# Re-timing the merged schedule: tile preparation, mixer and weight loads moved against the expert-row stream

A Trainium2 kernel in raw Bass, reviewed for correctness before it was run.

## The reference

~~~python
import math
import jax
import jax.numpy as jnp
from jax import lax
import numpy as np
D_MODEL = 1024
BATCH = 1
SEQ = 1024
DEPTH = 1
DEC_BATCH = 8
DEC_SEQ = 1
PAST_LEN = 8192
PAGE_SIZE = 128
GLA_HEADS = 4
GLA_DV = D_MODEL // GLA_HEADS
GLA_DK = GLA_DV // 2
GLA_GATE_RANK = 16
GLA_TAU = 16.0
GLA_QK = GLA_HEADS * GLA_DK
GLA_V = GLA_HEADS * GLA_DV
ML_HEADS = 4
ML_DH = D_MODEL // ML_HEADS
ML_W = ML_HEADS * ML_DH
CONV_W = 4
CHUNK = 64
PEER_HEADS = 8
PEER_DQ = 256
N_KEYS = 128
N_EXPERTS = N_KEYS * N_KEYS
PEER_TOPK = 16
TOKEN_BLOCK = 256
EPS = 1e-6
SPLITS = (GLA_QK, GLA_QK, GLA_V, GLA_V, GLA_GATE_RANK,
          ML_W, ML_W, ML_W, ML_HEADS, ML_HEADS, ML_W,
          D_MODEL, D_MODEL)
N_IN = (2 * GLA_QK + 2 * GLA_V + GLA_GATE_RANK + 4 * ML_W + 2 * ML_HEADS + 2 * D_MODEL)
kernel_name = "gla_mlstm_peer_hybrid_step"
def _rmsnorm(x, g):
    xf = x.astype(jnp.float32)
    y = xf * lax.rsqrt(jnp.mean(xf * xf, axis=-1, keepdims=True) + EPS)
    return (y * g.astype(jnp.float32)).astype(x.dtype)
def _headnorm(x, g, n_heads):
    shp = x.shape
    xf = x.astype(jnp.float32).reshape(shp[:-1] + (n_heads, shp[-1] // n_heads))
    y = xf * lax.rsqrt(jnp.mean(xf * xf, axis=-1, keepdims=True) + EPS)
    return y.reshape(shp) * g.astype(jnp.float32)
def _chunk_len(t):
    return CHUNK if t % CHUNK == 0 else t
def _to_chunks(x, n, l):
    b = x.shape[0]
    x = x.reshape((b, n, l) + x.shape[2:])
    return jnp.moveaxis(x, [1, 3], [0, 2])
def _from_chunks(o):
    o = jnp.moveaxis(o, [0, 2], [1, 3])
    return o.reshape((o.shape[0], o.shape[1] * o.shape[2]) + o.shape[3:])
def _gla(q, k, v, log_a, s0):
    t = q.shape[1]
    l = _chunk_len(t)
    n = t // l
    f32 = jnp.float32
    qc = _to_chunks(q.astype(f32), n, l)
    kc = _to_chunks(k.astype(f32), n, l)
    vc = _to_chunks(v.astype(f32), n, l)
    ac = _to_chunks(log_a.astype(f32), n, l)
    mask = jnp.tril(jnp.ones((l, l), dtype=bool))
    def step(s, inp):
        qb, kb, vb, ab = inp
        bc = jnp.cumsum(ab, axis=2)
        diff = bc[:, :, :, None, :] - bc[:, :, None, :, :]
        dec = jnp.exp(jnp.where(mask[:, :, None], diff, -jnp.inf))
        att = jnp.einsum('bhld,bhsd,bhlsd->bhls', qb, kb, dec)
        o = (jnp.einsum('bhld,bhdv->bhlv', qb * jnp.exp(bc), s)
             + jnp.einsum('bhls,bhsv->bhlv', att, vb))
        b_last = bc[:, :, -1, :]
        s = (s * jnp.exp(b_last)[..., None]
             + jnp.einsum('bhsd,bhsv->bhdv', kb * jnp.exp(b_last[:, :, None, :] - bc), vb))
        return s, o
    s, o = lax.scan(step, s0.astype(f32), (qc, kc, vc, ac))
    return _from_chunks(o), s
def _mlstm(q, k, v, i_pre, f_pre, c0, n0, m0):
    t = q.shape[1]
    l = _chunk_len(t)
    n = t // l
    f32 = jnp.float32
    qc = _to_chunks(q.astype(f32), n, l)
    kc = _to_chunks(k.astype(f32), n, l)
    vc = _to_chunks(v.astype(f32), n, l)
    lic = _to_chunks(i_pre.astype(f32), n, l)
    lfc = _to_chunks(jax.nn.log_sigmoid(f_pre.astype(f32)), n, l)
    mask = jnp.tril(jnp.ones((l, l), dtype=bool))
    def step(carry, inp):
        c, nv, m = carry
        qb, kb, vb, lib, lfb = inp
        b = jnp.cumsum(lfb, axis=-1)
        a_inter = b + m[..., None]
        dmat = jnp.where(mask, b[..., :, None] - b[..., None, :] + lib[..., None, :], -jnp.inf)
        m_t = jnp.maximum(a_inter, jnp.max(dmat, axis=-1))
        w_inter = jnp.exp(a_inter - m_t)
        s = jnp.einsum('bhld,bhsd->bhls', qb, kb) * jnp.exp(dmat - m_t[..., None])
        num = (w_inter[..., None] * jnp.einsum('bhld,bhdv->bhlv', qb, c)
               + jnp.einsum('bhls,bhsv->bhlv', s, vb))
        den = w_inter * jnp.einsum('bhld,bhd->bhl', qb, nv) + jnp.sum(s, axis=-1)
        h = num / jnp.maximum(jnp.abs(den), jnp.exp(-m_t))[..., None]
        b_last = b[..., -1]
        g_s = b_last[..., None] - b + lib
        m_new = jnp.maximum(b_last + m, jnp.max(g_s, axis=-1))
        f_c = jnp.exp(b_last + m - m_new)
        w_s = jnp.exp(g_s - m_new[..., None])
        c = f_c[..., None, None] * c + jnp.einsum('bhs,bhsd,bhsv->bhdv', w_s, kb, vb)
        nv = f_c[..., None] * nv + jnp.einsum('bhs,bhsd->bhd', w_s, kb)
        return (c, nv, m_new), h
    (c, nv, m), h = lax.scan(step, (c0.astype(f32), n0.astype(f32), m0.astype(f32)),
                             (qc, kc, vc, lic, lfc))
    return _from_chunks(h), c, nv, m
def _causal_conv(x, buf, w, b):
    t = x.shape[1]
    xp = jnp.concatenate([buf.astype(x.dtype), x], axis=1)
    y = b
    for j in range(CONV_W):
        y = y + w[j] * xp[:, j:j + t]
    return y, xp[:, xp.shape[1] - (CONV_W - 1):]
def _mixer(h, s_gla, s_c, s_n, s_m, s_conv, w_in, gla_w2, gla_b2, gla_norm_g,
           conv_w, conv_b, ml_i_b, ml_f_b, ml_norm_g, w_out):
    bsz, t, _ = h.shape
    proj = h @ w_in
    points = np.cumsum(np.array(SPLITS))[:-1].tolist()
    (aq, ak, av, ag, alr, bq, bk, bv, bi, bf, bo, gate_a, gate_b) = jnp.split(proj, points, axis=-1)
    log_a = jax.nn.log_sigmoid((alr @ gla_w2 + gla_b2).astype(jnp.float32)) / GLA_TAU
    q_a = aq.reshape(bsz, t, GLA_HEADS, GLA_DK) * (GLA_DK ** -0.5)
    k_a = ak.reshape(bsz, t, GLA_HEADS, GLA_DK)
    v_a = av.reshape(bsz, t, GLA_HEADS, GLA_DV)
    o_a, s_gla_new = _gla(q_a, k_a, v_a, log_a.reshape(bsz, t, GLA_HEADS, GLA_DK), s_gla)
    o_a = (_headnorm(o_a.reshape(bsz, t, GLA_V), gla_norm_g, GLA_HEADS).astype(h.dtype)
           * jax.nn.silu(ag))
    qk, conv_new = _causal_conv(jnp.concatenate([bq, bk], axis=-1), s_conv, conv_w, conv_b)
    qk = jax.nn.silu(qk)
    q_b, k_b = jnp.split(qk, 2, axis=-1)
    o_b, c_new, n_new, m_new = _mlstm(
        q_b.reshape(bsz, t, ML_HEADS, ML_DH),
        k_b.reshape(bsz, t, ML_HEADS, ML_DH) * (ML_DH ** -0.5),
        bv.reshape(bsz, t, ML_HEADS, ML_DH),
        bi + ml_i_b, bf + ml_f_b, s_c, s_n, s_m)
    o_b = (_headnorm(o_b.reshape(bsz, t, ML_W), ml_norm_g, ML_HEADS).astype(h.dtype)
           * jax.nn.sigmoid(bo))
    mix = (jax.nn.sigmoid(gate_a) * o_a + jax.nn.sigmoid(gate_b) * o_b) @ w_out
    return mix, s_gla_new, c_new, n_new, m_new, conv_new
def _peer(h, wq, subkeys, u_tab, v_tab):
    bsz, t, d = h.shape
    n_tok = bsz * t
    pad = (-n_tok) % TOKEN_BLOCK
    xf = jnp.pad(h.reshape(n_tok, d), ((0, pad), (0, 0)))
    blocks = xf.reshape(-1, TOKEN_BLOCK, d)
    def one(xb):
        q = (xb @ wq).reshape(TOKEN_BLOCK, PEER_HEADS, 2, PEER_DQ // 2)
        s = jnp.einsum('thcd,ckd->thck', q, subkeys)
        sv, si = lax.top_k(s, PEER_TOPK)
        cand = (sv[:, :, 0, :, None] + sv[:, :, 1, None, :]).reshape(TOKEN_BLOCK, PEER_HEADS, -1)
        cidx = (si[:, :, 0, :, None] * N_KEYS + si[:, :, 1, None, :]).reshape(TOKEN_BLOCK, PEER_HEADS, -1)
        top_v, top_pos = lax.top_k(cand, PEER_TOPK)
        eidx = jnp.take_along_axis(cidx, top_pos, axis=-1)
        g = jax.nn.softmax(top_v.astype(jnp.float32), axis=-1).astype(xb.dtype)
        u = u_tab[eidx]
        a = jax.nn.gelu(jnp.einsum('td,thkd->thk', xb, u), approximate=False)
        v = v_tab[eidx]
        return jnp.einsum('thk,thkd->td', g * a, v)
    out = lax.map(one, blocks).reshape(-1, d)[:n_tok]
    return out.reshape(bsz, t, d)
def _trunk(x, st_gla, st_c, st_n, st_m, st_conv,
           norm1_g, w_in, gla_w2, gla_b2, gla_norm_g, conv_w, conv_b, ml_i_b, ml_f_b,
           ml_norm_g, w_out, norm2_g, peer_wq, peer_subkeys, peer_u, peer_v, final_g):
    new_gla, new_c, new_n, new_m, new_conv = [], [], [], [], []
    for li in range(DEPTH):
        h = _rmsnorm(x, norm1_g[li])
        mix, sg, sc, sn, sm, sv = _mixer(
            h, st_gla[li], st_c[li], st_n[li], st_m[li], st_conv[li],
            w_in[li], gla_w2[li], gla_b2[li], gla_norm_g[li], conv_w[li], conv_b[li],
            ml_i_b[li], ml_f_b[li], ml_norm_g[li], w_out[li])
        x = x + mix
        x = x + _peer(_rmsnorm(x, norm2_g[li]), peer_wq[li], peer_subkeys[li], peer_u[li], peer_v[li])
        new_gla.append(sg.astype(x.dtype))
        new_c.append(sc.astype(x.dtype))
        new_n.append(sn.astype(x.dtype))
        new_m.append(sm.astype(x.dtype))
        new_conv.append(sv.astype(x.dtype))
    y = _rmsnorm(x, final_g)
    return (y, jnp.stack(new_gla), jnp.stack(new_c), jnp.stack(new_n),
            jnp.stack(new_m), jnp.stack(new_conv))
def setup_inputs(seed: int = 0) -> dict:
    key = jax.random.key(seed)
    ks = jax.random.split(key, 24)
    nrm = jax.random.normal
    f32 = jnp.float32
    d = D_MODEL
    inp = {}
    inp['x_prompt'] = nrm(ks[0], (BATCH, SEQ, d), f32)
    inp['x_sample'] = nrm(ks[1], (DEC_BATCH, DEC_SEQ, d), f32)
    inp['state_gla'] = 0.3 * nrm(ks[2], (DEPTH, DEC_BATCH, GLA_HEADS, GLA_DK, GLA_DV), f32)
    inp['state_mlstm_c'] = 0.3 * nrm(ks[3], (DEPTH, DEC_BATCH, ML_HEADS, ML_DH, ML_DH), f32)
    inp['state_mlstm_n'] = 0.3 * nrm(ks[4], (DEPTH, DEC_BATCH, ML_HEADS, ML_DH), f32)
    inp['state_mlstm_m'] = nrm(ks[5], (DEPTH, DEC_BATCH, ML_HEADS), f32)
    inp['state_conv'] = nrm(ks[6], (DEPTH, DEC_BATCH, CONV_W - 1, 2 * ML_W), f32)
    inp['norm1_g'] = 1.0 + 0.02 * nrm(ks[7], (DEPTH, d), f32)
    inp['w_in'] = nrm(ks[8], (DEPTH, d, N_IN), f32) * d ** -0.5
    inp['gla_w2'] = nrm(ks[9], (DEPTH, GLA_GATE_RANK, GLA_QK), f32) * GLA_GATE_RANK ** -0.5
    inp['gla_b2'] = 0.1 * nrm(ks[10], (DEPTH, GLA_QK), f32)
    inp['gla_norm_g'] = 1.0 + 0.02 * nrm(ks[11], (DEPTH, GLA_V), f32)
    inp['conv_w'] = nrm(ks[12], (DEPTH, CONV_W, 2 * ML_W), f32) * CONV_W ** -0.5
    inp['conv_b'] = 0.02 * nrm(ks[13], (DEPTH, 2 * ML_W), f32)
    inp['ml_i_b'] = 0.1 * nrm(ks[14], (DEPTH, ML_HEADS), f32)
    inp['ml_f_b'] = (jnp.linspace(3.0, 6.0, ML_HEADS, dtype=f32)[None, :]
                     + 0.1 * nrm(ks[15], (DEPTH, ML_HEADS), f32))
    inp['ml_norm_g'] = 1.0 + 0.02 * nrm(ks[16], (DEPTH, ML_W), f32)
    inp['w_out'] = nrm(ks[17], (DEPTH, d, d), f32) * d ** -0.5
    inp['norm2_g'] = 1.0 + 0.02 * nrm(ks[18], (DEPTH, d), f32)
    inp['peer_wq'] = nrm(ks[19], (DEPTH, d, PEER_HEADS * PEER_DQ), f32) * d ** -0.5
    inp['peer_subkeys'] = nrm(ks[20], (DEPTH, 2, N_KEYS, PEER_DQ // 2), f32) * (PEER_DQ // 2) ** -0.5
    inp['peer_u'] = nrm(ks[21], (DEPTH, N_EXPERTS, d), f32) * d ** -0.5
    inp['peer_v'] = nrm(ks[22], (DEPTH, N_EXPERTS, d), f32) * PEER_HEADS ** -0.5
    inp['final_g'] = 1.0 + 0.02 * nrm(ks[23], (d,), f32)
    return inp
def reference(x_prompt, x_sample, state_gla, state_mlstm_c, state_mlstm_n, state_mlstm_m,
              state_conv, norm1_g, w_in, gla_w2, gla_b2, gla_norm_g, conv_w, conv_b,
              ml_i_b, ml_f_b, ml_norm_g, w_out, norm2_g, peer_wq, peer_subkeys,
              peer_u, peer_v, final_g):
    bp = x_prompt.shape[0]
    dt = x_prompt.dtype
    z_gla = jnp.zeros((DEPTH, bp, GLA_HEADS, GLA_DK, GLA_DV), dt)
    z_c = jnp.zeros((DEPTH, bp, ML_HEADS, ML_DH, ML_DH), dt)
    z_n = jnp.zeros((DEPTH, bp, ML_HEADS, ML_DH), dt)
    z_m = jnp.zeros((DEPTH, bp, ML_HEADS), dt)
    z_conv = jnp.zeros((DEPTH, bp, CONV_W - 1, 2 * ML_W), dt)
    y_prompt, p_gla, p_c, p_n, p_m, p_conv = _trunk(
        x_prompt, z_gla, z_c, z_n, z_m, z_conv,
        norm1_g, w_in, gla_w2, gla_b2, gla_norm_g, conv_w, conv_b, ml_i_b, ml_f_b,
        ml_norm_g, w_out, norm2_g, peer_wq, peer_subkeys, peer_u, peer_v, final_g)
    y_sample, s_gla, s_c, s_n, s_m, s_conv = _trunk(
        x_sample, state_gla, state_mlstm_c, state_mlstm_n, state_mlstm_m, state_conv,
        norm1_g, w_in, gla_w2, gla_b2, gla_norm_g, conv_w, conv_b, ml_i_b, ml_f_b,
        ml_norm_g, w_out, norm2_g, peer_wq, peer_subkeys, peer_u, peer_v, final_g)
    return (y_prompt, y_sample, p_gla, p_c, p_n, p_m, p_conv, s_gla, s_c, s_n, s_m, s_conv)
_drawn_inputs = setup_inputs
def setup_inputs(seed=0):
    import zlib
    import numpy as np
    out = dict(_drawn_inputs(seed))
    spreads = {}
    factors = {'gla_norm_g': 43.977, 'ml_norm_g': 48.198, 'final_g': 24.081, 'norm2_g': 13.971}
    for name, (base, spread) in spreads.items():
        noise = np.random.default_rng([zlib.crc32(name.encode()), seed]).standard_normal(out[name].shape)
        drawn = base * np.exp(spread * noise) if base else spread * noise
        out[name] = jnp.asarray(drawn.astype(out[name].dtype))
    for name, factor in factors.items():
        out[name] = (out[name] * factor).astype(out[name].dtype)
    return out
~~~

## The kernel before

This version passed the check below.

Parts that the change does not touch are left out, as marked.

~~~python
from contextlib import ExitStack
import concourse.bass as bass
from concourse import mybir
F32 = mybir.dt.float32
U32 = mybir.dt.uint32
I32 = mybir.dt.int32
ALU = mybir.AluOpType
ACT = mybir.ActivationFunctionType
AX_X = mybir.AxisListType.X
P = 128
D = 1024
T = 1024
NS = 8
HEADS = 4
DK = 128
DV = 256
KT = D // P
CHUNKS = T // P
TAU = 16.0
EPS = 1e-6
CONV = 4
MLW = 1024
C_AQ, C_AK, C_AV, C_AG, C_LR = 0, 512, 1024, 2048, 3072
C_BQ, C_BK, C_BV, C_BI, C_BF = 3088, 4112, 5136, 6160, 6164
C_BO, C_GA, C_GB = 6168, 7192, 8216
RANK = 16
PH = 8
NK = 128
TOPK = 16
SLOTS = PH * TOPK
NEG = -3.0e38
def done(count):
    return count + 2
class Chain:
# ... lines 35 to 45 left out
    def end(self):
        assert self.count == self.per_step, (self.count, self.per_step)
def bc(ap, axis, n):
    a = ap.unsqueeze(axis)
# ... lines 50 to 75 left out
def norm1_and_gates(nc, io, res):
    used = []
    with ExitStack() as ctx:
        def sb(name, shape, dt=F32):
            return ctx.enter_context(nc.sbuf_tensor("a_" + name, shape, dt))
        def psum(name, shape):
            return ctx.enter_context(nc.psum_tensor("a_" + name, shape, F32))
        def sem(name):
            used.append(nc.alloc_semaphore(name=name))
# ... lines 85 to 261 left out
        def _(pe):
# ... lines 263 to 274 left out
            def gates(chunk, ahead):
# ... lines 276 to 278 left out
                h = res["hTs"] if sample else hc[:, hb]
                for q, (wt, lo, m) in enumerate(((w_lr, 0, RANK), (w_if, 0, HEADS), (w_if, HEADS, HEADS))):
                    for k in range(KT):
                        last = nc.tensor.matmul(if_ps[0:m, q, 0:w], wt[:, k, lo:lo + m], h[:, k, 0:w],
                                                start=(k == 0), stop=(k == KT - 1))
                last.then_inc(if_done, 1)
# ... lines 285 to 377 left out
GROUPS = (((C_AQ, DK), (C_AK, DK), (C_AV, DV)), ((C_BQ, DV), (C_BK, DV)), ((C_AG, DV), (C_GA, DV)),
          ((C_BO, DV), (C_GB, DV)), ((C_BV, DV),))
NG = len(GROUPS)
WIDTH = [sum(w for _, w in g) for g in GROUPS]
SUB = 32
NSUB = P // SUB
CLAMP = 40.0
GLA_SCALE = float(DK) ** -0.5
ML_SCALE = float(DV) ** -0.5
# ... lines 387 to 399 left out
def mixer(nc, io, res):
    with ExitStack() as ctx:
        def sb(name, shape, dt=F32):
            return ctx.enter_context(nc.sbuf_tensor("b_" + name, shape, dt))
        def psum(name, shape):
            return ctx.enter_context(nc.psum_tensor("b_" + name, shape, F32))
        def sem(name):
            sems.append(nc.alloc_semaphore(name=name))
# ... lines 408 to 430 left out
        S = sb("S", [P, DV])
# ... lines 432 to 443 left out
        inter = sb("inter", [P, DV + 1])
        num = sb("num", [P, DV + 1])
        C = sb("C", [P, 2, DV + 1])
        den = sb("den", [P, 4])
# ... lines 448 to 450 left out
        mixA = sb("mixA", [P, DV])
        mix = sb("mix", [P, DV])
        mT = sb("mT", [P, 2, 2, P])
        s_qkv = sb("s_qkv", [NS, 2 * DK + DV])
        s_bqk = sb("s_bqk", [NS, 2 * DV])
# ... lines 456 to 479 left out
        s_y, s_ey = (v[0:NS].rearrange("t a b -> t (a b)") for v in (y, ey))
        s_qn, s_mixA, s_mix, s_num = mixA[0:NS, :], mixA[0:NS, :], mix[0:NS, :], num[0:NS, 0:DV]
        pj = [psum(f"pj{i}", [P, 512]) for i in range(2)]
        trB = psum("trB", [P, 512])
# ... lines 484 to 569 left out
        def _(sp):
# ... lines 571 to 580 left out
            def store_mix(n, h, c, b):
                sp.wait_ge(mT_done, done(n + 1))
                sp.dma_start(res["mixT_d"][bass.ds(c, 1), :, bass.ds(2 * h, 2), :].rearrange("a p k t -> (a p) k t"),
                             mT[:, b]).then_inc(mix_stored[b], 16)
            def step(h, c, b, ahead):
                n = h * C0 + c
# ... lines 587 to 592 left out
            for a in range(2):
                for k in range(2 * HEADS):
                    lo = (a * 2 * HEADS + k) * P
                    sp.dma_start(taps_all[:, a, k, 0:CONV], io["conv_w"][:, lo:lo + P].rearrange("j p -> p j"))\
                        .then_inc(params_loaded, 16)
                sp.dma_start(taps_all[:, a, :, CONV:CONV + 1].rearrange("p k a -> p (k a)"),
# ... lines 599 to 674 left out
        def _(pe):
# ... lines 676 to 694 left out
            def step(h, c, b, turn, turn1, first_head=None, next_head=None):
# ... lines 696 to 740 left out
                for t in range(2):
                    last = nc.tensor.transpose(p4[:, t * P:(t + 1) * P], mix[:, t * P:(t + 1) * P], ident[:])
                last.then_inc(s4_done, 1)
            def project_sample(g, h):
# ... lines 745 to 812 left out
        def _(act):
# ... lines 814 to 835 left out
            def step(h, c, b, turn, ahead):
# ... lines 837 to 865 left out
                act.wait_ge(num_done, done(n + 1))
                nc.scalar.activation(sq[:, 1, :], num[:, 0:DV], ACT.Square, scale=den[:, 2:3], accum_out=stat[:, 0, 1:2])\
                    .then_inc(squares_done, 1)
                if ahead:
# ... lines 870 to 872 left out
                act.wait_ge(mix_stored[b], 16 * turn + 16)
                nc.scalar.activation(mT[:, b].rearrange("p k t -> p (k t)"), p4[:, 0:2 * P], ACT.Copy)\
                    .then_inc(mT_done, 1)
            nc.scalar.activation(s_a_all[:], res["lsig_s"][:], ACT.Exp, scale=1.0 / TAU).then_inc(s_a_done, 1)
# ... lines 877 to 910 left out
        def _(dve):
# ... lines 912 to 949 left out
            def step(h, c, b, turn, ahead):
# ... lines 951 to 995 left out
                for i in range(NSUB):
                    m, lo = (i + 1) * SUB, i * SUB
                    nc.vector.tensor_tensor(attT[0:m, lo:lo + SUB], trA[0:m, 256 + lo:256 + lo + SUB],
                                            res["upper"][0:m, lo:lo + SUB], ALU.mult)
                nc.vector.tensor_tensor(sT[:], trA[:, 384:512], pw[:], ALU.mult).then_inc(att_done, 1)
                if ahead:
                    gate_a(n + 1, h, 1 - b)
                dve.wait_ge(s3_done, done(n + 1))
                chain(nc.vector.tensor_tensor(num[:], pnum[:, 0:DV + 1], inter[:], ALU.add))
                chain(nc.vector.scalar_tensor_tensor(out=den[:, 0:1], in0=num[:, DV:DV + 1], scalar=-1.0,
                                                     in1=num[:, DV:DV + 1], op0=ALU.mult, op1=ALU.max))
                chain(nc.vector.tensor_tensor(den[:, 1:2], den[:, 0:1], gc[:, b, 2:3], ALU.max))
                nc.vector.reciprocal(den[:, 2:3], den[:, 1:2]).then_inc(num_done, 1)
# ... lines 1009 to 1019 left out
                nc.vector.scalar_tensor_tensor(out=mixA[:], in0=pgla[:, 0:DV], scalar=stat[:, 2, 0:1],
                                               in1=gateA[:, b, :], op0=ALU.mult, op1=ALU.mult)
                chain(nc.vector.scalar_tensor_tensor(out=mix[:], in0=num[:, 0:DV], scalar=comb[:],
                                                     in1=gateB[:, b, :], op0=ALU.mult, op1=ALU.mult))
                nc.vector.tensor_tensor(mix[:], mix[:], mixA[:], ALU.add).then_inc(mix_done, 1)
                chain.end()
                if ahead:
# ... lines 1027 to 1086 left out
                dve.wait_ge(s_outer_done[i], done(h + 1))
                for q in range(NS):
                    got = s_banks[q // 2][:, (q % 2) * DV:(q % 2 + 1) * DV]
                    if i == 0:
                        state, f = s_S[:, q, :], s_a[:, q:q + 1]
                    else:
                        tok = (i - 1) * 4 + q // 2
                        state, f = s_C[:, tok, q % 2, :], s_f[:, tok:tok + 1]
                    last = nc.vector.scalar_tensor_tensor(out=state, in0=state, scalar=f, in1=got,
                                                          op0=ALU.mult, op1=ALU.add)
                last.then_inc(s_update_done[i], 1)
            def sample_mix(h):
                chain = sample_chain
                dve.wait_ge(s_out_done, done(h + 1))
                nc.vector.tensor_copy(s_num, pnum[0:NS, 0:DV])
                chain(nc.vector.scalar_tensor_tensor(out=s_den[:, 0:1], in0=s_den[:, 3:4], scalar=-1.0,
                                                     in1=s_den[:, 3:4], op0=ALU.mult, op1=ALU.max))
                chain(nc.vector.tensor_tensor(s_den[:, 1:2], s_den[:, 0:1], s_gc[:, 2:3], ALU.max))
                nc.vector.reciprocal(s_den[:, 2:3], s_den[:, 1:2]).then_inc(s_num_done, 1)
                dve.wait_ge(s_squares_done, done(h + 1))
                dve.wait_ge(s4_done, done(h * C0))
                chain(rsqrt_pair(chain, nc.vector, s_stat, DV))
                chain(nc.vector.tensor_tensor(s_comb[:], s_den[:, 2:3], s_stat[:, 2, 1:2], ALU.mult))
                nc.vector.scalar_tensor_tensor(out=s_mixA, in0=pgla[0:NS, 0:DV], scalar=s_stat[:, 2, 0:1],
                                               in1=s_gateA[:], op0=ALU.mult, op1=ALU.mult)
                chain(nc.vector.scalar_tensor_tensor(out=s_mix, in0=s_num, scalar=s_comb[:],
                                                     in1=s_gateB[:], op0=ALU.mult, op1=ALU.mult))
                nc.vector.tensor_tensor(s_mix, s_mix, s_mixA, ALU.add).then_inc(s_mix_done, 1)
                dve.wait_ge(s_mT_done, done(h + 1))
                nc.vector.tensor_scalar(res["mixTs"][:, bass.ds(2 * h, 2), :],
                                        trA[:, 0:2 * NS].rearrange("p (k t) -> p k t", k=2), 1.0, None, ALU.mult)\
                    .then_inc(s_end_done, 1)
                chain.end()
            with dve.Fori(0, HEADS) as h:
                turn = h * (C0 // 2)
                dve.wait_ge(state_stored, 48 * h + 48)
                nc.vector.memset(S[:], 0.0)
                nc.vector.memset(C[:], 0.0)
                nc.vector.memset(cbuf[:, 1, :, P:], 0.0)
                for a in range(2):
                    last = nc.vector.tensor_copy(taps[:, a], taps_all[:, a, bass.ds(2 * h, 2), :])
                last.then_inc(head_ready, 1)
                dve.wait_ge(head_ready, done(h + 1))
                sample_inputs(h)
                sample_masks(h)
                sample_update(0, h)
                sample_update(1, h)
                gate_a(h * C0, h, 0)
                sample_update(2, h)
                gate_b(h * C0, h, 0)
                sample_mix(h)
                with dve.Fori(0, C0 // 2 - 1) as j:
                    step(h, 2 * j, 0, turn + j, True)
                    step(h, 2 * j + 1, 1, turn + j, True)
                step(h, C0 - 2, 0, turn + C0 // 2 - 1, True)
                step(h, C0 - 1, 1, turn + C0 // 2 - 1, False)
    nc.clear_and_free_semaphores(sems)
    nc.all_engine_barrier()
C1 = CHUNKS - C0
STEPS = HEADS * C1
RU = 4
RV = 5
V_LAG = 4
TILES = CHUNKS + 1
RING = 5
ZT = 64
EXTRA = 13200
def after(eng, sem, count):
    if count > 0:
        eng.wait_ge(sem, count)
def place(m):
    return m // C1, C0 + m % C1, m % 2
COST = {"out": 3.6, "norm2": 4.5, "hT": 2.4, "q": 3.6, "qT": 0.8, "sc": 0.8, "best": 2.4, "sums": 2.2, "pick": 2.6,
        "softmax": 1.0, "idxT": 0.5, "p": 3.6, "gate": 2.0, "pre": 2.5, "t1": 1.5, "powers": 1.2, "conv": 1.0,
        "kq": 1.8, "tap": 1.2, "ev": 0.7, "y": 1.2, "ey": 0.7, "qk": 3.0, "s2": 3.0, "s2e": 1.2, "att": 1.5, "s3": 3.2,
        "num": 1.3, "squares2": 1.0, "cst": 1.3, "mix": 4.5, "s4": 0.8, "mT": 0.5}
def begin_items(n):
    order = [("search_in", n, 0)] if n in (0, C0) else []
    return order + [("tile_in", n, 0)] + [("out", n, k) for k in range(4)] + [("norm2", n, 0), ("x2_out", n, 0)]
def search_items(n, after_head, ending):
    order = [("hT", n, 0)]
    for t in range(PH + 3):
        if t < PH:
            order += [("q", n, t)]
        else:
            third = len(ending) * (t - PH) // 3
            order += ending[third:len(ending) * (t - PH + 1) // 3]
        if t >= 3:
            order += [("best", n, t - 3)]
        if 1 <= t < PH + 1:
            order += [("qT", n, t - 1)]
        if t >= 3:
            order += [("sums", n, t - 3)]
        if 2 <= t < PH + 2:
            order += [("sc", n, t - 2)]
        if t >= 3:
            order += [("pick", n, t - 3)] + after_head(t - 3)
    order += [("softmax", n, 0)]
    if n < CHUNKS:
        order += [("idxT", n, 0)]
    return order
def prepare_items(n, ending=()):
    return begin_items(n) + search_items(n, lambda hd: [], list(ending))
def mixer_items():
    order = [("mixer_in", 0, 0)] + [("chunk_in", x, 0) for x in range(2)] + [("gain_in", 0, 0)]
    order += [("w_in", 0, g) for g in range(NG)] + [("gates_in", x, 0) for x in range(2)] + [("state_in", 0, 0)]
    for g in range(NG):
        order += [("p", 0, 2 * g), ("p", 0, 2 * g + 1), ("ev", 0, g)]
        if g in (2, 3):
            order += [("gate", 0, g)]
    order += [("chunk_in", 2, 0)]
    for m in range(STEPS):
        x = m + 1
        def project(g):
            if x == STEPS:
                return []
            more = [("w_in", x // C1 + 1, g)] if x % C1 == C1 - 1 and x + 1 < STEPS else []
            if g == NG - 1 and x + 2 < STEPS:
                more += [("chunk_in", x + 2, 0)]
            return [("p", x, 2 * g), ("p", x, 2 * g + 1)] + more
        def ahead(*items):
            return list(items) if x < STEPS else []
        last = m % C1 == C1 - 1
        order += [("pre", m, 0), ("t1", m, 0)]
        if last:
            order += [("conv_out", m, 0)]
        order += [("powers", m, 0)] + project(0) + [("conv", m, 0), ("kq", m, 0), ("tap", m, 0)] + ahead(("ev", x, 0))
        order += project(1) + [("y", m, j) for j in range(1, CONV)] + [("ey", m, 0)] + ahead(("ev", x, 1))
        order += project(2) + [("qk", m, 0), ("s2", m, 0)] + ahead(("ev", x, 2))
        order += project(3) + [("s2e", m, 0), ("att", m, 0)] + ahead(("gate", x, 2))
        order += [("s3", m, 0), ("num", m, 0), ("squares2", m, 0), ("cst", m, 0)] + project(4)
        order += [("mix", m, 0)] + ahead(("ev", x, 3)) + [("s4", m, 0)] + ahead(("ev", x, 4))
        order += [("mT", m, 0), ("mix_out", m, 0)]
        if m + 2 < STEPS:
            order += [("gates_in", m + 2, 0)]
        if last:
            order += [("state_out", m // C1, 0)]
            if m + 1 < STEPS:
                order += [("state_in", m // C1 + 1, 0)]
        order += ahead(("gate", x, 3))
        if x < STEPS and x % C1 == C1 - 1 and x + 1 < STEPS:
            order += [("gain_in", x // C1 + 1, 0)]
    return order
def rows_items():
    slots = []
    for i in range(-1, CHUNKS):
        extra = {20: [("xr_in", i + 1, 0)]}
        if i >= 0:
            extra[36], extra[68] = [("fill", i, 2)], [("fill", i, 3)]
        if 0 <= i < C0 - 2:
            extra[10] = [("h2_in", i + 2, 0)]
        if i == CHUNKS - 1:
            extra[2] = [("spread", CHUNKS, 0)]
            extra[38] = [("start", CHUNKS, 0)]
            for h in range(PH):
                extra.setdefault(40 + 4 * h, []).append(("us", CHUNKS, h))
                extra.setdefault(84 + 4 * h, []).append(("vs", CHUNKS, h))
            extra[58] = [("gelu_s", CHUNKS, 0), ("weigh_s", CHUNKS, 0)]
            extra[74] = [("gelu_s", CHUNKS, 1), ("weigh_s", CHUNKS, 1)]
            extra[122] = [("squares", CHUNKS, 0), ("final", CHUNKS, 0), ("store_y", CHUNKS, 0)]
        for o in range(SLOTS):
            slot = list(extra.get(o, []))
            if i >= 0:
                slot.append(("v", i, o))
            k = o + V_LAG if i >= 0 else o + EARLY
            if i + 1 < CHUNKS and k < SLOTS:
                slot.append(("u", i + 1, k))
            slots.append(slot)
        lead = [[("u", i + 2, k)] for k in range(V_LAG)] if i + 2 < CHUNKS else [[]] * V_LAG
        n = i + 1
        ends = []
        if n < CHUNKS:
            ends += [("gelu", n, 0)] + lead[0] + [("weigh", n, 0)] + lead[1] + [("wT", n, 0)]
        if i >= 0:
            ends += [("squares", i, 0)]
        ends += lead[2]
        if i >= 0:
            ends += [("final", i, 0), ("store_y", i, 0)]
        if n < CHUNKS:
            ends += [("fill", n, 0), ("fill", n, 1), ("start", n, 0)] + lead[3]
        slots[-1] += ends
    return slots
SOON = 1
EARLY = 3 * (PH - 1)
def merged_schedule():
    def early_rows(hd):
        return [("u", 0, 3 * hd + t) for t in range(3)] if hd < PH - 1 else []
    def with_rows_in(items, n):
        at = items.index(("x2_out", n, 0)) + 1
        return items[:at] + [("h2_in", n, 0)] + items[at:]
    order = with_rows_in(begin_items(0), 0) + search_items(0, early_rows, [])
    slots = rows_items()
    def chain(tiles):
        items = begin_items(tiles[0]) if tiles else []
        for n in tiles:
            items += search_items(n, lambda hd: [], begin_items(n + 1) if n + 1 in tiles else [])
        return items
    spans = [(with_rows_in(chain(range(1, SOON + 1)), 1), 0, SLOTS - 8),
             (chain(range(SOON + 1, C0)) + mixer_items() + with_rows_in(prepare_items(C0), C0), SLOTS, C0 * SLOTS - 8)]
    for n in range(C0 + 1, TILES):
        items = prepare_items(n)
        lo = (n - 1) * SLOTS
        spans.append((with_rows_in(items, n) if n < CHUNKS else items, lo, lo + SLOTS - 10))
    work = [[] for _ in slots]
    for items, lo, hi in spans:
        cost = [COST.get(what, 0.0) for what, n, k in items]
        done_cost, total = 0.0, sum(cost)
        for item, c in zip(items, cost):
            work[lo + min(int((hi - lo) * done_cost / total), hi - lo - 1)].append(item)
            done_cost += c
    for background, slot in zip(work, slots):
        order += background + slot
    return order
def merged(nc, io, res):
    with ExitStack() as ctx:
        def sb(name, shape, dt=F32):
            return ctx.enter_context(nc.sbuf_tensor("c_" + name, shape, dt))
        def psum(name, shape):
            return ctx.enter_context(nc.psum_tensor("c_" + name, shape, F32))
        def sem(name):
            return ctx.enter_context(nc.semaphore("c_" + name))
        weights = res["weights"]
        extra = sb("extra", [P, EXTRA])
        wout = out_weights(res)
        wq_a = weights[:, KT * D:].rearrange("p (k n) -> p k n", n=2 * PH * DK)
        wq_b = extra[:, 0:3 * 2 * PH * DK].rearrange("p (k n) -> p k n", n=2 * PH * DK)
        taken = [3 * 2 * PH * DK]
        def take(n):
            taken[0] += n
            assert taken[0] <= EXTRA, taken
            return extra[:, taken[0] - n:taken[0]]
        g2 = take(D)
        mT = take(D).rearrange("p (k t) -> p k t", k=KT)
        hT = take(D).rearrange("p (k t) -> p k t", k=KT)
        x2 = take(D)
        h2p = take(D)
        qs = take(2 * DK)
        qT = take(2 * P).rearrange("p (c t) -> p c t", c=2)
        rest = take(2 * NK).rearrange("p (c k) -> p c k", c=2)
        cand = take(TOPK * TOPK)
        crest = take(TOPK * TOPK)
        hot = take(2 * TOPK * TOPK).rearrange("p (c a b) -> p c a b", c=2, a=TOPK)
        taken[0] = 0
        w = [group_weights(res, g_) for g_ in range(NG)]
        hc = take(2 * D).rearrange("p (b k t) -> p b k t", b=2, k=KT)
        qkv = take(2 * (2 * DK + DV)).rearrange("p (b n) -> p b n", b=2)
        bqk = take(2 * DV)
        v1 = take(DV + 1)
        eA = take(2 * DV)
        gateA = take(2 * DV).rearrange("p (b n) -> p b n", b=2)
        gateB = take(DV)
        gtmp = take(DV)
        gains = take(2 * DV).rearrange("p (a n) -> p a n", a=2)
        dcy = take(2 * P).rearrange("p (b n) -> p b n", b=2)
        refs = take(NSUB + 1)
        dif_flat = take((NSUB + 2) * P)
        dif = dif_flat.rearrange("p (i t) -> p i t", t=P)
        sq = dif_flat[:, 0:2 * DV].rearrange("p (a n) -> p a n", a=2)
        e0 = take(P)
        kI = take((NSUB + 1) * P).rearrange("p (i t) -> p i t", t=P)
        qI, q0, attT, klast = take(P), take(P), take(P), take(P)
        S = take(DV)
        taps = take(2 * 2 * HEADS * (CONV + 1)).rearrange("p (a k j) -> p a k j", a=2, k=2 * HEADS)
        cbuf = take(4 * (CONV - 1 + P)).rearrange("p (k t) -> p k t", k=4)
        y = take(4 * P).rearrange("p (k t) -> p k t", k=4)
        ey = take(4 * P).rearrange("p (k t) -> p k t", k=4)
        qkT = take(4 * P).rearrange("p (k t) -> p k t", k=4)
        mb = take(2 * P).rearrange("p (b n) -> p b n", b=2)
        fcb = take(2).rearrange("p (b n) -> p b n", b=2)
        pw, sT = take(P), take(P)
        kw = take(DV)
        inter, num = take(DV + 1), take(DV + 1)
        C = take(2 * (DV + 1)).rearrange("p (t n) -> p t n", t=2)
        den = take(4)
        statB = take(8).rearrange("p (a b) -> p a b", a=4)
        comb = take(1)
        mixA, mix = take(DV), take(DV)
        mixT = take(2 * P).rearrange("p (k t) -> p k t", k=2)
        subT = sb("subT", [P, 2, NK])
        xr = sb("xr", [P, D])
        h2 = sb("h2", [P, 2, D])
        fg = sb("fg", [P, D])
        ub = sb("ub", [P, RU, D])
        vb = sb("vb", [P, RV, D])
        yt = sb("yt", [P, D])
        Z = sb("Z", [P, ZT * SUB + SUB])
        sv = sb("sv", [P, 2, TOPK])
        si = sb("si", [P, 2, TOPK], U32)
# ... lines 1375 to 1385 left out
        g = sb("g", [P, RING, PH * TOPK])
        a = sb("a", [P, 2, SLOTS])
        ga = sb("ga", [P, SLOTS])
        weight = sb("weight", [P, SLOTS])
        stat = sb("stat", [P, 4])
        fin = sb("fin", [P, 2])
# ... lines 1392 to 1509 left out
        def _(sp):
            def search_in(n):
                if n:
                    sp.wait_ge(mT_done, STEPS)
# ... lines 1514 to 1523 left out
                sp.dma_start(wq_b, io["peer_wq"].rearrange("(k p) n -> p k n", p=P)[:, 5:KT, :]).then_inc(wq_loaded, 16)
            def tile_in(n):
                after(sp, x2_stored, 16 * n)
                after(sp, out_done, n)
                if n < CHUNKS:
                    sp.dma_start(x2, io["x_prompt"][n * P:(n + 1) * P]).then_inc(x_loaded, 16)
                    sp.dma_start(mT.rearrange("p k t -> p (k t)"),
                                 res["mixT_d"][n].rearrange("p k t -> p (k t)")).then_inc(mT_loaded, 16)
                else:
                    sp.dma_start(x2[0:NS], io["x_sample"]).then_inc(x_loaded, 16)
            def x2_out(n, rows):
                sp.wait_ge(h2_done, n + 1)
                sp.dma_start(res["x2_d"][n, 0:rows], x2[0:rows]).then_inc(x2_stored, 16)
                sp.dma_start(res["h2_d"][n, 0:rows], h2p[0:rows]).then_inc(h2_stored, 16)
            def h2_in(n):
                sp.wait_ge(h2_stored, 16 * n + 16)
                if n >= 2:
                    sp.wait_ge(u_used, u_turn[n - 2, SLOTS - 1] + 1)
                sp.dma_start(h2[:, n % 2, :], res["h2_d"][n]).then_inc(h2_loaded[n % 2], 16)
            def xr_in(n, rows):
# ... lines 1544 to 1552 left out
            def spread_sample():
                slot = CHUNKS % RING
                places = [slice(k * NS, (k + 1) * NS) for k in range(TOPK)]
                sp.wait_ge(h2_stored, 16 * CHUNKS + 16)
                sp.wait_ge(u_used, u_turn[CHUNKS - 2, SLOTS - 1] + 1)
                for to in places:
                    sp.dma_start(h2[to, 0, :], res["h2_d"][CHUNKS, 0:NS]).then_inc(rows_loaded, 16)
# ... lines 1560 to 1566 left out
            def mixer_in():
# ... lines 1568 to 1571 left out
                for a_ in range(2):
                    for k in range(2 * HEADS):
                        lo = (a_ * 2 * HEADS + k) * P
                        sp.dma_start(taps[:, a_, k, 0:CONV], io["conv_w"][:, lo:lo + P].rearrange("j p -> p j"))\
                            .then_inc(taps_loaded, 16)
                    sp.dma_start(taps[:, a_, :, CONV:CONV + 1].rearrange("p k a -> p (k a)"),
# ... lines 1578 to 1626 left out
            for what, n, k in order:
                if what == "search_in":
                    search_in(n)
                elif what == "tile_in":
                    tile_in(n)
                elif what == "x2_out":
                    x2_out(n, rows_of(n))
                elif what == "h2_in":
                    h2_in(n)
                elif what == "xr_in":
                    xr_in(n, rows_of(n))
# ... lines 1638 to 1693 left out
        def _(pe):
            for what, n, k in order:
                rows, b, hh = rows_of(n), n % 2, n * PH + k
                if what == "out":
# ... lines 1698 to 1703 left out
                    for kt in range(4 * part, 4 * part + 4):
                        src = mT[:, kt, :] if n < CHUNKS else res["mixTs"][:, kt, :]
                        last = nc.tensor.matmul(pj[half][0:rows, :], src, wout[:, kt, half * 512:(half + 1) * 512],
                                                start=(kt == 0), stop=(kt == KT - 1))
# ... lines 1708 to 1808 left out
                elif what == "s3":
# ... lines 1810 to 1823 left out
                    last.then_inc(s3_done, 1)
                elif what == "s4":
                    pe.wait_ge(mix_done, n + 1)
                    for t in range(2):
                        last = nc.tensor.transpose(pW[:, t * P:(t + 1) * P], mix[:, t * P:(t + 1) * P], ident[:])
                    last.then_inc(s4_done, 1)
                elif what == "v":
# ... lines 1831 to 1834 left out
                    for half in range(2):
                        for o in (k - 1, k):
                            turn, s, j, at = v_turn[n, o], o // NSUB, o % NSUB, o % ZT
                            if half == 0:
                                pe.wait_ge(v_loaded[turn % RV], 16 * (turn // RV) + 16)
                            lo = at * SUB + SUB - 1 - s
                            last = nc.tensor.matmul(acc[half][j * SUB:(j + 1) * SUB, :], Z[:, lo:lo + SUB],
                                                    vb[:, turn % RV, half * 512:(half + 1) * 512],
                                                    start=False, stop=(s == SUB - 1), tile_position=(0, j * SUB))
# ... lines 1844 to 1855 left out
        def _(act):
# ... lines 1857 to 1862 left out
            for what, n, k in order:
# ... lines 1864 to 1924 left out
                elif what == "s2e":
# ... lines 1926 to 1930 left out
                    nc.scalar.activation(inter, pZ[:, 0:DV + 1], ACT.Copy, scale=gate_of(c, h, 1))\
                        .then_inc(s2_evac_done, 1)
                elif what == "squares2":
                    act.wait_ge(s3_done, n + 1)
                    nc.scalar.activation(sq[:, 0, :], pY[:, 0:DV], ACT.Square, accum_out=statB[:, 0, 0:1])
                    act.wait_ge(num_done, n + 1)
                    nc.scalar.activation(sq[:, 1, :], num[:, 0:DV], ACT.Square, scale=den[:, 2:3],
                                         accum_out=statB[:, 0, 1:2]).then_inc(msquares_done, 1)
                elif what == "mT":
                    act.wait_ge(s4_done, n + 1)
                    after(act, mix_stored, 16 * n)
# ... lines 1942 to 1946 left out
                elif what == "gelu":
                    act.wait_ge(u_used, u_turn[n, SLOTS - 1] + 1)
                    after(act, w_done, n)
                    nc.scalar.activation(ga[:], a[:, b, :], ACT.Gelu).then_inc(gelu_done, 1)
# ... lines 1951 to 1961 left out
                elif what == "squares":
                    turn = v_turn[n, SLOTS - 1 if n < CHUNKS else PH - 1]
                    act.wait_ge(v_used, turn + 1)
                    after(act, y_stored, 16 * f_turn[n])
# ... lines 1966 to 1975 left out
        def _(dve):
# ... lines 1977 to 1986 left out
            gate_chain = Chain(dve, gate_order)
            def norm2(n, b, rows):
                chain = norm_chain
                dve.wait_ge(out_done, n + 1)
# ... lines 1991 to 2023 left out
            def best_sums(n, hd, rows):
# ... lines 2025 to 2032 left out
                chain(nc.vector.max_index(out=t_p[:, 8:16], in_max=t_v[:, 8:16], in_values=c_out))
            def pick(n, hd, ring, rows):
                chain = keys_chain
                t_v, t_p = tv[0:rows], tp[0:rows]
# ... lines 2037 to 2094 left out
            def masked(m):
                dve.wait_ge(s2_done, m + 1)
                for i in range(NSUB):
                    m_, lo = (i + 1) * SUB, i * SUB
                    nc.vector.tensor_tensor(attT[0:m_, lo:lo + SUB], pY[0:m_, 256 + lo:256 + lo + SUB],
                                            res["upper"][0:m_, lo:lo + SUB], ALU.mult)
                nc.vector.tensor_tensor(sT, pY[:, 384:512], pw, ALU.mult).then_inc(att_done, 1)
            def gate(x, g_):
# ... lines 2103 to 2115 left out
            def numerator(m):
                h, c, b = place(m)
                dve.wait_ge(s3_done, m + 1)
                step_chain(nc.vector.tensor_tensor(num, pW[:, 0:DV + 1], inter, ALU.add))
                step_chain(nc.vector.scalar_tensor_tensor(out=den[:, 0:1], in0=num[:, DV:DV + 1], scalar=-1.0,
                                                          in1=num[:, DV:DV + 1], op0=ALU.mult, op1=ALU.max))
                step_chain(nc.vector.tensor_tensor(den[:, 1:2], den[:, 0:1], gate_of(c, h, 2), ALU.max))
                nc.vector.reciprocal(den[:, 2:3], den[:, 1:2]).then_inc(num_done, 1)
# ... lines 2124 to 2130 left out
            def mix_heads(m):
# ... lines 2132 to 2139 left out
                nc.vector.scalar_tensor_tensor(out=mixA, in0=pY[:, 0:DV], scalar=statB[:, 2, 0:1],
                                               in1=gateA[:, b, :], op0=ALU.mult, op1=ALU.mult)
                step_chain(nc.vector.scalar_tensor_tensor(out=mix, in0=num[:, 0:DV], scalar=comb,
                                                          in1=gateB, op0=ALU.mult, op1=ALU.mult))
                nc.vector.tensor_tensor(mix, mix, mixA, ALU.add).then_inc(mix_done, 1)
            def final_norm(n, rows):
                chain = final_chain
# ... lines 2147 to 2157 left out
            for what, n, k in order:
                rows, b = rows_of(n), n % 2
                if what == "norm2":
                    norm2(n, b, rows)
                elif what == "best":
                    best_keys(n, k, rows)
                elif what == "sums":
                    best_sums(n, k, rows)
                elif what == "pick":
                    pick(n, k, n % RING, rows)
                elif what == "softmax":
                    softmax(n, n % RING, rows)
# ... lines 2170 to 2220 left out
                elif what == "gate":
                    gate(n, k)
                elif what == "num":
                    numerator(n)
                elif what == "cst":
                    update_c(n)
                elif what == "mix":
                    mix_heads(n)
def build(nc, io):
    with ExitStack() as ctx:
        ctx.enter_context(nc.allow_non_contiguous_dma(reason="small vectors laid over partitions"))
        def sb(name, shape, dt=F32):
            return ctx.enter_context(nc.sbuf_tensor(name, shape, dt))
        def dram(name, shape):
            return nc.dram_tensor(name, shape, F32, kind="Internal").ap()
        res = {
# ... lines 2237 to 2248 left out
            "w_loaded": [ctx.enter_context(nc.semaphore(f"w_loaded{g}")) for g in range(NG)],
# ... lines 2250 to 2254 left out
            "wq_loaded": ctx.enter_context(nc.semaphore("wq_loaded")),
            "wout_loaded": ctx.enter_context(nc.semaphore("wout_loaded")),
        }
        with ExitStack() as gates:
            def gb(name, shape):
                return gates.enter_context(nc.sbuf_tensor(name, shape, F32))
# ... lines 2261 to 2266 left out
_INS = ["x_prompt", "x_sample", "state_gla", "state_mlstm_c", "state_mlstm_n", "state_mlstm_m", "state_conv",
        "norm1_g", "w_in", "gla_w2", "gla_b2", "gla_norm_g", "conv_w", "conv_b", "ml_i_b", "ml_f_b", "ml_norm_g",
        "w_out", "norm2_g", "peer_wq", "peer_subkeys", "peer_u", "peer_v", "final_g"]
_OUTS = {"y_prompt": (T, D), "y_sample": (NS, D), "p_gla": (HEADS, DK, DV), "p_c": (HEADS, DV, DV),
         "p_n": (HEADS, DV), "p_m": (HEADS,), "p_conv": (CONV - 1, 2 * MLW), "s_gla": (NS, HEADS, DK, DV),
         "s_c": (NS, HEADS, DV, DV), "s_n": (NS, HEADS, DV), "s_m": (NS, HEADS), "s_conv": (NS, CONV - 1, 2 * MLW)}
_SHAPES = {"y_prompt": (1, T, D), "y_sample": (NS, 1, D)}
def kernel(**inputs):
# ... lines 2275 to 2280 left out
    for name in _INS:
# ... lines 2282 to 2284 left out
        io[name] = nc.dram_tensor(f"in_{name}", a.shape, _mybir.dt.from_np(a.dtype), kind="ExternalInput").ap()
    for name, shape in _OUTS.items():
        io[name] = nc.dram_tensor(f"out_{name}", shape, _mybir.dt.float32, kind="ExternalOutput").ap()
    build(nc, io)
    r = _run(nc, [arrays], core_ids=[0])
    return tuple(r.results[0][f"out_{name}"].reshape(_SHAPES.get(name, (1,) + (shape if name[0] == "s" else (1,) + shape)))
                 for name, shape in _OUTS.items())
~~~

## The change

The merged phase interleaves background work (tile preparation and the remaining mixer chunks) with the stream of gathered expert rows. This version prepares tiles 1 to C0-1 in one burst, spreads the mixer over the slots that follow, and lets tile C0 run on into its own row block. Unhandled "pause" items reserve schedule room while the swapped weights load, and a tile's activations are requested ahead of the large weight loads. A build-time assertion checks that every `u` row follows the `pick` that produces its index.

~~~diff
--- before.py
+++ after.py
@@ -1158,12 +1158,14 @@
     return m // C1, C0 + m % C1, m % 2
 COST = {"out": 3.6, "norm2": 4.5, "hT": 2.4, "q": 3.6, "qT": 0.8, "sc": 0.8, "best": 2.4, "sums": 2.2, "pick": 2.6,
         "softmax": 1.0, "idxT": 0.5, "p": 3.6, "gate": 2.0, "pre": 2.5, "t1": 1.5, "powers": 1.2, "conv": 1.0,
         "kq": 1.8, "tap": 1.2, "ev": 0.7, "y": 1.2, "ey": 0.7, "qk": 3.0, "s2": 3.0, "s2e": 1.2, "att": 1.5, "s3": 3.2,
-        "num": 1.3, "squares2": 1.0, "cst": 1.3, "mix": 4.5, "s4": 0.8, "mT": 0.5}
+        "num": 1.3, "squares2": 1.0, "cst": 1.3, "mix": 4.5, "s4": 0.8, "mT": 0.5, "pause": 30.0}
 def begin_items(n):
-    order = [("search_in", n, 0)] if n in (0, C0) else []
-    return order + [("tile_in", n, 0)] + [("out", n, k) for k in range(4)] + [("norm2", n, 0), ("x2_out", n, 0)]
+    order = [("tile_in", n, 0)] + [("search_in", n, 0)] if n in (0, C0) else [("tile_in", n, 0)]
+    if n == C0:
+        order += [("pause", n, 0)]
+    return order + [("out", n, k) for k in range(4)] + [("norm2", n, 0), ("x2_out", n, 0)]
 def search_items(n, after_head, ending):
     order = [("hT", n, 0)]
     for t in range(PH + 3):
         if t < PH:
@@ -1189,8 +1191,9 @@
     return begin_items(n) + search_items(n, lambda hd: [], list(ending))
 def mixer_items():
     order = [("mixer_in", 0, 0)] + [("chunk_in", x, 0) for x in range(2)] + [("gain_in", 0, 0)]
     order += [("w_in", 0, g) for g in range(NG)] + [("gates_in", x, 0) for x in range(2)] + [("state_in", 0, 0)]
+    order += [("pause", 0, 0)]
     for g in range(NG):
         order += [("p", 0, 2 * g), ("p", 0, 2 * g + 1), ("ev", 0, g)]
         if g in (2, 3):
             order += [("gate", 0, g)]
@@ -1233,9 +1236,9 @@
         extra = {20: [("xr_in", i + 1, 0)]}
         if i >= 0:
             extra[36], extra[68] = [("fill", i, 2)], [("fill", i, 3)]
         if 0 <= i < C0 - 2:
-            extra[10] = [("h2_in", i + 2, 0)]
+            extra[60] = [("h2_in", i + 2, 0)]
         if i == CHUNKS - 1:
             extra[2] = [("spread", CHUNKS, 0)]
             extra[38] = [("start", CHUNKS, 0)]
             for h in range(PH):
@@ -1265,9 +1268,8 @@
         if n < CHUNKS:
             ends += [("fill", n, 0), ("fill", n, 1), ("start", n, 0)] + lead[3]
         slots[-1] += ends
     return slots
-SOON = 1
 EARLY = 3 * (PH - 1)
 def merged_schedule():
     def early_rows(hd):
         return [("u", 0, 3 * hd + t) for t in range(3)] if hd < PH - 1 else []
@@ -1280,14 +1282,15 @@
         items = begin_items(tiles[0]) if tiles else []
         for n in tiles:
             items += search_items(n, lambda hd: [], begin_items(n + 1) if n + 1 in tiles else [])
         return items
-    spans = [(with_rows_in(chain(range(1, SOON + 1)), 1), 0, SLOTS - 8),
-             (chain(range(SOON + 1, C0)) + mixer_items() + with_rows_in(prepare_items(C0), C0), SLOTS, C0 * SLOTS - 8)]
+    spans = [(with_rows_in(chain(range(1, C0)), 1), SLOTS - 64, 2 * SLOTS - 20),
+             (mixer_items(), 2 * SLOTS - 20, C0 * SLOTS - 64),
+             (with_rows_in(prepare_items(C0), C0), C0 * SLOTS - 64, C0 * SLOTS + 44)]
     for n in range(C0 + 1, TILES):
         items = prepare_items(n)
-        lo = (n - 1) * SLOTS
-        spans.append((with_rows_in(items, n) if n < CHUNKS else items, lo, lo + SLOTS - 10))
+        lo = (n - 1) * SLOTS + (46 if n == C0 + 1 else 0)
+        spans.append((with_rows_in(items, n) if n < CHUNKS else items, lo, (n - 1) * SLOTS + SLOTS - 10))
     work = [[] for _ in slots]
     for items, lo, hi in spans:
         cost = [COST.get(what, 0.0) for what, n, k in items]
         done_cost, total = 0.0, sum(cost)
@@ -1295,8 +1298,11 @@
             work[lo + min(int((hi - lo) * done_cost / total), hi - lo - 1)].append(item)
             done_cost += c
     for background, slot in zip(work, slots):
         order += background + slot
+    for n in range(CHUNKS):
+        for k in range(SLOTS):
+            assert order.index(("u", n, k)) > order.index(("pick", n, k // TOPK))
     return order
 def merged(nc, io, res):
     with ExitStack() as ctx:
         def sb(name, shape, dt=F32):
~~~

## The check

The check is the build for the chip, then a run in the instruction-level simulator with its race detector on. The run must end, and the outputs must be finite and agree with the reference within bounds. The ways it can end:

A. it passes
B. a data race: two accesses to the same memory (SBUF, PSUM or DRAM) that nothing orders, a PSUM bank conflict among them
C. a semaphore race: a wait that different increments can meet, or an increment or clear that is not ordered with a wait and can change what the wait sees
D. deadlock or hang: instructions wait on each other for ever, whether the build finds the cycle, the simulator stops, or the run times out
E. NaN or inf turns up in an output or on the way
F. wrong values: finite, but they differ from the reference by more than the check allows
G. a read of memory that was never written or still holds another tile's data, or an access out of bounds
H. the build refuses the kernel: no space, an operand or instruction that the hardware rules do not allow, or a check of the builder such as low-precision accumulation
I. the chip stops the program with an error

## The review, before the run

C0 and several wait sites are not shown. The span arithmetic suggests C0 = 6: the mixer costs about 656 over 468 slots and tile C0 costs 152 over 108, both near 1.4 per slot. With C0 = 4 the mixer would need about 6 per slot. C0 = 6 is assumed below.

**Schedule construction.** The conditional in `begin_items` parses as `(tile_in + search_in) if … else tile_in`. Spans are contiguous: 64–236, 236–704, 704–812, then tile 7 from 814. Tiles and mixer therefore keep their relative order. "pause" matches no visible branch and emits nothing.

**`u` after `pick`.** Tile 1's first `pick` lands near slot 76, and its first `u` is in slot 127. Tile C0's first `pick` costs about 74.3 of 152, which is relative slot 52. Its first `u` is at relative slot 63. Later picks come about every 9 slots against 16 slots per head of rows. The new assertion holds.

**`h2` double buffer.** `h2_in(n)` waits for `h2_stored` and for `u_used` of tile n-2. At `extra[60]`, `h2_in(2)` is in slot 188. `x2_out(2)` is near slot 101 and `u(0,127)` is in slot 106. `h2_in(C0)` is near slot 738, long after `u(C0-2,127)`. SP never waits on its own later item.

**`tile_in(C0)` before `search_in(C0)`.** This drops `sp.wait_ge(mT_done, STEPS)` from in front of the `x2` and `mT` loads. In `extra`, `mT` is 7168–8192, over `kI`, `qI`, `q0`, `attT` and `klast`. `x2` is 9216–10240, over `y`, `ey` and `qkT`.
- The last `mix_out` precedes it on SP and presumably waits for the same `mT_done` count, as `store_mix` does. That gives the same guard.
- `S` (8198–8454), which outgoing DMAs read, and `cbuf` (8534–9058) do not overlap either load.
- `mixT_d[C0]` was last written at step STEPS-C1. ACT's `after(act, mix_stored, 16 * n)` before the final `mT` covers that store when C1 is at least 2.
- Later writers of `extra`, apart from the loads in `search_in` itself, follow `out(C0)`, which should need the weights reloaded after the waits in `search_in`.

**Semaphore counts.** `x_loaded`, `mT_loaded` and `x2_stored` are counted by tile, and tile order is unchanged. The `Chain` objects follow program order on one engine.

**Tile ring, the least trusted place.** `RING = 5`, so tile 5 reuses tile 0's slot.
- Tile 5's picks fall near slots 214–235. Tile 0's `u` gathers end at slot 106 and `weigh(0)` is in slot 127. The index and `g` entries are therefore free.
- The transposed indices live longer if they use the same ring. `idxT(5)` falls near slot 235, while `v(0,o)` occupies slots 128–255. `v(0,107)` to `v(0,127)` are still to be gathered, so six tiles are live in five places.
- Before the change `idxT(5)` came near slot 377, after `squares(0)` had waited for all of `v(0)`.

The result depends on hidden code:
- With no wait on tile n-RING's `v`, it is a data race with the gathers.
- With that wait on DVE, DVE stops before `u(1,111…)`. The four `ub` buffers fill, the gather queue stops, `v(0,127)` never arrives, and the kernel deadlocks.
- With that wait on ACT, ACT only idles. Up to `v(0,127)`, slots 236–255 hold loads, the mixer pause (about 21 slots), `v` and `u`, and nothing visible there needs ACT.

Visible guards such as `u_turn[n - 2, SLOTS - 1] + 1` show a habit of explicit reuse waits. ACT is also the natural engine for this copy. The suspicion is not closed by a visible line.

**Numerics, shapes, initialisation.** No instruction changes its operands, shape or dtype. PSUM sharing keeps the same order within the background, and row-block ends already fell among search and mixer items.

Chances: A 0.47, B 0.23, C 0.02, D 0.20, E 0.01, F 0.03, G 0.02, H 0.01, I 0.01

Forecast: A

## The result

The version deadlocked.

~~~text
DeadlockException: Deadlock detected!
simulate(): machine quiescent with 6 timeline(s) still parked — deadlock:
  core 0 I-16106: parked on SemWait { wait: SyncWait { sync_type: semaphore, id: 151, ant_name: Some("c_w_done"), wait_mode: sem_ge_imm, wait_value: Some(4), wait_reg: None }, receive_overhead_ns: 12 }
  core 0 I-20102: parked on SemWait { wait: SyncWait { sync_type: semaphore, id: 130, ant_name: Some("c_qT_done"), wait_mode: sem_ge_imm, wait_value: Some(37), wait_reg: None }, receive_overhead_ns: 8 }
  core 0 I-20104: parked on DeviceAcquire { device: Engine { engine: Activation, component: WAIT_STAGE }, role: OTHER, parts: DeviceParts { mask: 65535, mode: 0 } }
  core 0 I-24817: parked on SemWait { wait: SyncWait { sync_type: semaphore, id: 150, ant_name: Some("c_gelu_done"), wait_mode: sem_ge_imm, wait_value: Some(4), wait_reg: None }, receive_overhead_ns: 11 }
  core 0 I-4145: parked on SemWait { wait: SyncWait { sync_type: semaphore, id: 158, ant_name: Some("c_y_done"), wait_mode: sem_ge_imm, wait_value: Some(3), wait_reg: None }, receive_overhead_ns: 0 }
  core 0 I-7912: parked on SemWait { wait: SyncWait { sync_type: semaphore, id: 148, ant_name: Some("c_u_used"), wait_mode: sem_ge_imm, wait_value: Some(514), wait_reg: None }, receive_overhead_ns: 8 }
  Core 0: DVE waits for ACT, ACT waits for PE, PE waits for DVE.
  The program has branches, so an instruction said to be still to come may never run.
  Core 0: DVE is stuck at I-24817 (EventSemaphore, just before kernel.py:2189): c_gelu_done (Sem150) is 3 and must be >= 4. ACT I-20105 (Activation, kernel.py:1956) would add 1, but comes 3 instructions after I-20102, where ACT is stuck; 4 more instructions would add to it.
  Core 0: ACT is stuck at I-20102 (Activation, kernel.py:1886): c_qT_done (Sem130) is 36 and must be >= 37. PE I-16123 (Matmult, kernel.py:1746) would add 1, but comes 12 instructions after I-16106, where PE is stuck; 35 more instructions would add to it.
  Core 0: PE is stuck at I-16106 (EventSemaphore, just before kernel.py:1763): c_w_done (Sem151) is 3 and must be >= 4. DVE I-24818 (TensorTensor, kernel.py:2189) would add 1, but comes 1 instruction after I-24817, where DVE is stuck; 4 more instructions would add to it.
  Core 0: PL is stuck at I-7912 (RegisterMove, just before kernel.py:1672): c_u_used (Sem148) is 513 and must be >= 514. DVE I-28521 (ISA, kernel.py:2184) would add 1, but comes 3 instructions after I-24817, where DVE is stuck; 518 more instructions would add to it.
[cut]
~~~

## The repair

A later version passed the same check. Against the failing version:

~~~diff
--- before.py
+++ after.py
@@ -1162,31 +1162,29 @@
         "num": 1.3, "squares2": 1.0, "cst": 1.3, "mix": 4.5, "s4": 0.8, "mT": 0.5, "pause": 30.0}
 def begin_items(n):
     order = [("tile_in", n, 0)] + [("search_in", n, 0)] if n in (0, C0) else [("tile_in", n, 0)]
     if n == C0:
         order += [("pause", n, 0)]
     return order + [("out", n, k) for k in range(4)] + [("norm2", n, 0), ("x2_out", n, 0)]
 def search_items(n, after_head, ending):
     order = [("hT", n, 0)]
     for t in range(PH + 3):
+        if t >= 3:
+            order += [("best", n, t - 3), ("sums", n, t - 3)]
+        if 2 <= t < PH + 2:
+            order += [("sc", n, t - 2)]
+        if 1 <= t < PH + 1:
+            order += [("qT", n, t - 1)]
         if t < PH:
             order += [("q", n, t)]
         else:
             third = len(ending) * (t - PH) // 3
             order += ending[third:len(ending) * (t - PH + 1) // 3]
-        if t >= 3:
-            order += [("best", n, t - 3)]
-        if 1 <= t < PH + 1:
-            order += [("qT", n, t - 1)]
-        if t >= 3:
-            order += [("sums", n, t - 3)]
-        if 2 <= t < PH + 2:
-            order += [("sc", n, t - 2)]
         if t >= 3:
             order += [("pick", n, t - 3)] + after_head(t - 3)
     order += [("softmax", n, 0)]
     if n < CHUNKS:
         order += [("idxT", n, 0)]
     return order
 def prepare_items(n, ending=()):
     return begin_items(n) + search_items(n, lambda hd: [], list(ending))
 def mixer_items():
~~~

## Which parts matter

Each of these was run through the same check:

- only the part of the repair at lines 1171 to 1171 (from `if t < PH:`) of the failing version: failed with a data race ("PsumBankConflict: PSUM bank conflict (core 0): Activation READ(c_pY) and the earlier PE WRITE(c_pY) both use PSUM bank 3, partitions 0-31, and nothing orders them: the earlier instruction is PE instruction #1791 and engine Activation is only synchronized with PE instructions through #1781. Two engines may not access one 2048-byte PSUM bank within the same 32-partition quadrant at the same time, reads included and whether or not their bytes overlap (here partitions 0-127 on PE and 0-127 on Activation): the bank is one single-ported RAM per partition and t")
- only the part of the repair at lines 1176 to 1183 (from `if t >= 3:`) of the failing version: was refused by the build ("AssertionError:  /   line 2286, in kernel: build(nc, io) /   line 2264, in build: merged(nc, io, res)")

## Why

SP, PE, ACT and DVE, whose loops are printed, all walk one list, `order`, so an item that waits only on earlier items cannot close a cycle among them. `search_items` holds a pair that breaks this. In trip `t` it appends `order += [("q", n, t)]`, then `best`, and only then `order += [("qT", n, t - 1)]`. There is one `qs` buffer (`qs = take(2 * DK)`), so ACT's part of `q` of head t must wait until PE's `qT` of head t-1 has read it. That is a wait on a later item.

The tool shows this wait. With `hh = n * PH + k`, item `("q", 4, 5)` has hh = 37, and ACT waits for `c_qT_done` >= 37. The 37th increment is `qT` of tile 4, head 4. ACT's line 1886 is left out. Its place three instructions before `gelu` rules out ACT's own part of `("qT", 4, 4)`, which comes later.

The changed span put a row-block end inside the pair. `C0 * SLOTS - 64` plus 63 is `C0 * SLOTS - 1`, the last slot of a block. The tool's counts, tile 4 meeting tile 3's `gelu`, fit C0 = 4, so that slot is 511.
- Tile C0's items cost 152.0 over 108 slots.
- The cost before `("q", 4, 5)` is 89.3, and int(108 × 89.3 / 152) = 63, which is slot 511. It is the only background item there.
- The cost before `("qT", 4, 4)` is 95.3, which gives 67, slot 515.

Code order is therefore `q`(4,5), then the end of slot 511 with `gelu`(3), `u`(4,0), `weigh`(3), `u`(4,1), `wT`(3), and later `qT`(4,4).
- ACT holds at `q`(4,5), before `gelu`(3), and needs PE's `qT`(4,4).
- PE holds at `wT`(3), before `qT`(4,4), and needs `c_w_done` >= 4 from DVE.
- DVE holds at `weigh`(3) and needs `c_gelu_done` >= 4 from ACT.

`c_u_used` at 513 agrees: 4 × 128 rows plus `u`(4,0). The Pool and SP waits follow from the cycle.

The order inside `search_items` is old. The earlier version ended tile C0's span at `C0 * SLOTS - 8`, slot 504, so slot 511 could not split its pair. In the failing version tiles 1 to 3 cross slot 127 only at tile 1's last `sums`, after its last `qT`. Slots 255 and 383 hold mixer items.

The repair emits `best`, `sums`, `sc` and `qT` of earlier heads before `q` of head t. `qT`(t-1) now precedes `q`(t) at every possible cut, so the cycle is removed, not merely moved. Slot 511 now receives `best`(4,2), whose scores come from `sc`(4,2) one trip earlier. The spans, "pause", the `tile_in` order and `extra[60]` are unchanged and the run passes, so they are not faults in themselves. The span only exposed the pair.

The part runs do not isolate a smaller cure. Inserting the new lines alone emits `best`, `sums`, `sc` and `qT` twice and ends in a PSUM bank conflict. Deleting the old lines alone leaves those items out and ends in an `AssertionError` whose text is not printed. The two parts are one move.

Not settled: whether moving only `qT` before `q` would do (not run). The single `qT` buffer suggests that `qT`(t-1) likewise waits for `sc`(t-2), which the old order placed later. The move of `sc` would remove that too, but no message shows it.

## On a chip

Yes, it would hang there as well: the three waits form a cycle through in-order instruction streams, and no timing breaks it. The Trainium skill's page "Debugging Trainium Hangs" lists an unsatisfiable set of semaphore waits as a cause of a kernel hang, and such a run ends as an execution timeout.

## The review in hindsight

The review passed the fault at this step: "PSUM sharing keeps the same order within the background, and row-block ends already fell among search and mixer items." It assumed that a row-block end may fall anywhere among search items. Outside the tile ring, where it did weigh `idxT(5)` against later `v(0)` items, no pair of background items was checked for a wait that points forward in the list.

The printed code allowed that check. `search_items` puts `("q", n, t)` before `("qT", n, t - 1)`, and `qs = take(2 * DK)` is one buffer, so the later `q` must wait for the earlier `qT`. The review already had the total of 152 and named relative slot 63 of tile C0's span. Relative slot 63 is `C0 * SLOTS - 1` for any C0, and the cost before `q` of head 5 falls in it. The wrong guess C0 = 6, for a line left out, did not hide this.

That guess did carry the section on the tile ring. The tool's counts fit C0 = 4, where tile 5 is first prepared from slot 558, so six live tiles do not arise there. The review gave D a chance of 0.20, but for the stalled gathers, not for this cycle.

## What to carry to other kernels

When several engines follow one ordered list of items, list every wait that points at a later item; such a pair is safe only while nothing that closes the loop is inserted between its two items. When a change moves the places where another stream is interleaved, compute which items each cut separates, above all at block ends where one engine waits on another. It is better to order the items so that each waits only on earlier ones, as the repair did for `qT` and `q`, because then a cut between the two no longer leaves a wait that points forward.
